# A change to a kernel

A Trainium2 kernel in Tile for eight cores. Each change is traced through the code before it is run; then its result is given, and at the end why.

## The inputs

From the reference program:

~~~python
D_MODEL = 1024
BATCH = 1
SEQ = 1024
DEPTH = 1
GRID_W = 64
CTX_LEN = 256
NA_HEADS = 8
NA_DH = 64
NA_W = NA_HEADS * NA_DH
NA_KH = 8
NA_KW = 16
GDN_HEADS = 4
GDN_DK = 128
GDN_DV = 128
GDN_W = GDN_HEADS * GDN_DV
GDN_QKV_W = 2 * GDN_HEADS * GDN_DK + GDN_W
GDN_CHUNK = 64
CONV_K = 5
ROPE_AXIS_DIM = GDN_DK // 2
ROPE_BASE = 10000.0
EPS = 1e-6
MIX_W = NA_W + GDN_W
IN_WIDTHS = (NA_W, NA_W, NA_W, NA_W, GDN_QKV_W, GDN_W, 2 * GDN_HEADS, 2 * GDN_HEADS)
IN_DIM = sum(IN_WIDTHS)
IN_SPLITS = tuple(int(s) for s in np.cumsum(IN_WIDTHS)[:-1])
kernel_name = 'hybrid_natten_gdn_diffusion_block'
_drawn_inputs = setup_float32
def setup_float32(seed: int = 0) -> dict:
    key = jax.random.key(0)
    ks = jax.random.split(key, 16)
    f32 = jnp.float32
    nrm = lambda kk, shape, s: jax.random.normal(kk, shape, f32) * s
    x = nrm(ks[0], (BATCH, SEQ, D_MODEL), 1.0)
    c = nrm(ks[1], (BATCH, D_MODEL), 1.0)
    ctx = nrm(ks[2], (BATCH, CTX_LEN, D_MODEL), 1.0)
    c_ctx = nrm(ks[3], (D_MODEL,), 1.0)
    w_ada = nrm(ks[4], (DEPTH, D_MODEL, 3 * D_MODEL), 0.5 * D_MODEL ** -0.5)
    b_ada = nrm(ks[5], (DEPTH, 3 * D_MODEL), 0.01)
    g_pre = 1.0 + nrm(ks[6], (DEPTH, D_MODEL), 0.02)
    g_post = 1.0 + nrm(ks[7], (DEPTH, D_MODEL), 0.02)
    w_in = nrm(ks[8], (DEPTH, D_MODEL, IN_DIM), D_MODEL ** -0.5)
    conv_w = nrm(ks[9], (DEPTH, CONV_K, GDN_QKV_W), CONV_K ** -0.5)
    rpb = nrm(ks[10], (DEPTH, NA_HEADS, 2 * NA_KH - 1, 2 * NA_KW - 1), 0.1)
    A_log = jnp.log(jax.random.uniform(ks[11], (DEPTH, 2, GDN_HEADS), f32, 1.0, 16.0))
    dt = jnp.exp(jax.random.uniform(ks[12], (DEPTH, 2, GDN_HEADS), f32,
                                    math.log(1e-3), math.log(1e-1)))
    dt_bias = dt + jnp.log(-jnp.expm1(-dt))
    gdn_norm_w = 1.0 + nrm(ks[13], (DEPTH, GDN_DV), 0.02)
    w_out = nrm(ks[14], (DEPTH, MIX_W, D_MODEL), MIX_W ** -0.5)
    return {'x': x, 'c': c, 'ctx': ctx, 'c_ctx': c_ctx, 'w_ada': w_ada, 'b_ada': b_ada,
            'g_pre': g_pre, 'g_post': g_post, 'w_in': w_in, 'conv_w': conv_w, 'rpb': rpb,
            'A_log': A_log, 'dt_bias': dt_bias, 'gdn_norm_w': gdn_norm_w, 'w_out': w_out}
def setup_float32(seed=0):
    import zlib
    import numpy as np
    out = dict(_drawn_inputs(seed))
    spreads = {}
    factors = {'b_ada': 4.821, 'g_pre': 6.551, 'g_post': 8.0, 'rpb': 8.0, 'gdn_norm_w': 8.0}
    for name, (base, spread) in spreads.items():
        noise = np.random.default_rng([zlib.crc32(name.encode()), seed]).standard_normal(out[name].shape)
        drawn = base * np.exp(spread * noise) if base else spread * noise
        out[name] = jnp.asarray(drawn.astype(out[name].dtype))
    for name, factor in factors.items():
        out[name] = (out[name] * factor).astype(out[name].dtype)
    return out
def setup_inputs():
    return {k: jnp.asarray(v).astype(jnp.bfloat16) for k, v in setup_float32(0).items()}
~~~

## The kernel

This version passes the check below. Parts that the changes do not touch are left out, as marked.

~~~python
import numpy as np
import ml_dtypes
from concourse import mybir
import concourse.bass as bass
from concourse.libnrt import get_dma_mask_from_physical, logical_to_physical_core_id
from concourse.kernels.custom_comms.mesh import (
    tile_mesh_allgather_device,
    tile_mesh_alltoall_device,
)
AF = mybir.ActivationFunctionType
ALU = mybir.AluOpType
AX = mybir.AxisListType
BF = mybir.dt.bfloat16
HF = mybir.dt.float16
F32 = mybir.dt.float32
NEG = -1.0e30
G8 = [list(range(8))]
KSET = [(0, 4), (0, 4), (0, 5), (1, 6), (2, 7), (3, 8), (4, 8), (4, 8)]
LEVELS = [1, 2, 4, 8, 16, 32, 64]
def input_shard_spec():
    a8 = ("core_a", "core_b", "hbm")
    return {"w_ada": (None, None, a8), "x": (None, a8, None), "ctx": (None, a8, None)}
def _bf(a):
    return np.ascontiguousarray(np.asarray(a, np.float32).astype(ml_dtypes.bfloat16))
def _hf(a):
    return np.ascontiguousarray(np.asarray(a, np.float32).astype(np.float16))
def _mkap(ap, dims):
    from concourse.ap import AP
    return AP(tensor=ap.tensor, offset=ap.offset, ap=dims)
def _peers(arm):
    base = arm.logical - arm.logical % 8
    def to(r):
        ph = logical_to_physical_core_id(base + r, arm.node_id_4)
        return ph % 8, get_dma_mask_from_physical(int(arm) % 128, ph)
    return arm.logical % 8, to
def _arrivals(arm):
    base = arm.logical - arm.logical % 8
    me = int(arm) % 128
    return sum(bin(get_dma_mask_from_physical(logical_to_physical_core_id(base + q, arm.node_id_4), me)).count("1") for q in range(8))
def _tables():
    t = {}
    eye = np.eye(128, dtype=np.float32)
    rev = eye[::-1].copy()
    dirc = np.zeros((2, 128, 2), np.float32)
    dirc[0, :, 1] = 1
# ... lines 46 to 53 left out
    C = np.concatenate([np.cos(ar), np.cos(ar), np.cos(ac), np.cos(ac)], 1)
    S = np.concatenate([-np.sin(ar), np.sin(ar), -np.sin(ac), np.sin(ac)], 1)
# ... lines 56 to 91 left out
def kernel(tc, ins, outs):
    nc = tc.nc
    out = outs[0]
    T = _tables()
    D = {k: nc.inline_tensor(v, name="tb_" + k) for k, v in T.items()}
    sy = nc.sync
    from contextlib import ExitStack
    with ExitStack() as es:
# ... lines 100 to 102 left out
        dp = es.enter_context(tc.tile_pool(name="dp", bufs=1, space=bass.MemoryType.DRAM))
        tmp = es.enter_context(tc.sbuf_pool(name="tmp", bufs=1))
        def bank(dt=F32, name="b"):
            return ps.tile([128, 512 if dt == F32 else 1024], dt, name=name, tag="b")
        def t_(shape, dt=HF, name=None, tag=None):
            return sb.tile(shape, dt, name=name, tag=tag or name)
# ... lines 109 to 138 left out
        pid_v = nc.vector.partition_id()
        dr_v = nc.vector.snap(pid_v % 2)
        pid_a = nc.scalar.partition_id()
        dr_a = nc.scalar.snap(pid_a % 2)
        pid_p = nc.gpsimd.partition_id()
        dr_p = nc.gpsimd.snap(pid_p % 2)
        pid_t = nc.tensor.partition_id()
        dr_t = nc.tensor.snap(pid_t % 2)
        hd_v = nc.vector.snap(pid_v // 2)
        bcol = nc.vector.snap(dr_v * 4 + pid_v // 2)
        wv = ins["w_in"][0].rearrange("(k p) n -> p k n", p=128)
        wg = t_([128, 8, 3, 128], BF, name="wg")
        alog = t_([128, 2], BF, name="alog")
        def ldg(s):
            sy.dma_start(out=wg[:, :, s, :], in_=wv[:, :, bass.ds(hd * 128 + (2048 + 512 * s), 128)])
        ldg(1)
        ldg(0)
# ... lines 156 to 158 left out
        nc.vector.memset(nhalf[:], -0.5)
        nc.vector.memset(ss[:, bass.ds(dr_v, 1)], 1.0)
        nc.vector.memset(ss[:, bass.ds(hd_v, 1)], 1.0)
        gg2 = t_([128, 42], F32, name="gg2")
        nc.vector.memset(gg2[:], 0.0)
# ... lines 164 to 172 left out
        scr = dp.tile([1, 640], BF, name="scr")
# ... lines 174 to 176 left out
        def warm(n, rhs):
            wm = bank(F32, "wm")
            w = rhs.shape[-1]
            for _ in range(n):
                last = nc.tensor.matmul(wm[:, 0:w], identb, rhs, start=True, stop=True)
            return last
# ... lines 183 to 187 left out
        def pt_(shape, name, dt=F32):
            return sb.tile(shape, dt, name=name)
        junk = tmp.tile([128, 1024], BF, name="junk", tag="junk", bufs=2)
        junk2 = tmp.tile([128, 1024], BF, name="junkb", tag="junk", bufs=2)
# ... lines 192 to 196 left out
        def rstd(r_, c_, n_):
            nc.vector.tensor_tensor(out=r_[:], in0=ss[0:n_, c_:c_ + 1], in1=ss[0:n_, c_ + 1:c_ + 2], op=ALU.add)
            nc.vector.tensor_scalar(out=r_[:], in0=r_[:], scalar1=1.0 / 1024, scalar2=1e-6, op0=ALU.mult, op1=ALU.add)
            return nc.gpsimd.tensor_tensor(out=r_[:], in0=r_[:], in1=nhalf[0:n_, 0:1], op=ALU.pow)
# ... lines 201 to 207 left out
        wm0 = bank(F32, "wm")
        nc.tensor.matmul(wm0[:, 0:128], identb, cb[:, bass.ds(dr_t * 128, 128)], start=True, stop=True)
        warm(2, cb[:])
        pX = [ps2.tile([128, 1024], F32, name=f"pX{i}", tag="na") for i in range(2)]
        def px_(k):
            return pX[k // 2 % 2][:, (k // 4 * 2 + k % 2) * 128:(k // 4 * 2 + k % 2) * 128 + 128]
# ... lines 214 to 220 left out
        for h in range(4):
            hv = pX[h % 2][:, h // 2 * 256:h // 2 * 256 + 256].rearrange("p (a b) -> p a b", a=2)
            hsl[h] = (nc.vector.tensor_copy if h % 2 else nc.scalar.copy)(out=hs[h][:], in_=hv)
        def send_h(cc, h):
            return cc.remote_dma_broadcast_einops(hT[h][:].rearrange("p r k c -> p r (k c)"), hs[h][:].rearrange("p k c -> p (k c)"),
                                                  remote_sem=cc.sems[h], repeat="R p f -> S p R f")
# ... lines 227 to 253 left out
        wtm = t_([128, 8, 208], BF, name="wtm")
        sy.dma_start(out=alog[:, 0:1], in_=ins["A_log"][0].rearrange("d h -> (d h)")[bass.ds(dr * 4 + hd, 1)].partition_broadcast(128))
        sy.dma_start(out=alog[:, 1:2], in_=ins["dt_bias"][0].rearrange("d h -> (d h)")[bass.ds(dr * 4 + hd, 1)].partition_broadcast(128))
        perm = t_([128, 128], name="perm")
        sy.dma_start(out=perm[:], in_=D["perm"][bass.ds(dr, 1)].rearrange("o p n -> (o p) n"))
        dirf = t_([128, 130], F32, name="dirf")
        sy.dma_start(out=dirf[:], in_=D["dirf"][bass.ds(dr, 1)].rearrange("o p n -> (o p) n"))
        permf = dirf[:, 0:128]
        with tc.issue_after(mpl.ins):
# ... lines 263 to 271 left out
        with tc.issue_after(msi.ins):
            cw = t_([128, 15], F32, name="cw")
            nc.vector.tensor_copy(out=cw[:].rearrange("p (s t o) -> p s t o", s=3, o=1), in_=cwp[:, 0:60].rearrange("p (t s h) -> p s t h", s=3, h=4)[:, :, :, bass.ds(hd_v, 1)])
            gps_ = pt_([128, 8], "gps_")
            nc.vector.tensor_copy(out=gps_[:], in_=gpp[:, 0:8])
# ... lines 277 to 289 left out
        nc.vector.tensor_tensor(out=madd[:], in0=mall[:].rearrange("p r (j v) -> p (r j) v", v=2),
                                in1=pvs[:, 16:40].unsqueeze(2).to_broadcast([128, 24, 2]), op=ALU.add)
        Gm = t_([128, 8, 2], F32, name="Gm")
        nc.vector.scalar_tensor_tensor(out=Gm[:], in0=madd[:, 8:16, :], scalar=1.0, in1=pvs[:, 40:48].unsqueeze(2).to_broadcast([128, 8, 2]),
                                       op0=ALU.add, op1=ALU.mult)
        shb = t_([128, 8], name="shb")
        nc.vector.tensor_copy(out=shb[:], in_=madd[:, 0:8, 0])
        wgs = t_([128, 8, 3, 128], name="wgs")
        def scaled(dst, src, k, eng):
            if eng == "v":
                return nc.vector.tensor_scalar(out=dst, in0=src, scalar1=Gm[:, k, 0:1], scalar2=None, op0=ALU.mult)
            if eng == "p":
                return nc.gpsimd.tensor_scalar(out=dst, in0=src, scalar1=Gm[:, k, 0:1], scalar2=None, op0=ALU.mult)
            return nc.scalar.activation(out=dst, in_=src, func=AF.Identity, scale=Gm[:, k, 0:1])
# ... lines 304 to 322 left out
        gnw = t_([128, 128], BF, name="gnw")
        wout = t_([128, 8, 1024], BF, name="wout")
        with tc.issue_after(trig.ins):
            nc.gpsimd.memset(ch[0:1, 0:1], 0.0)
            nc.gpsimd.memset(wtm[0:1, :, 192:193], 0.0)
            for w_ in (ropet, wtm, wqk, tri, gnw, wout, nmask, sel):
                nc.gpsimd.memset(w_[(slice(0, 1),) + (slice(None),) + (slice(0, 1),) * (len(w_.shape) - 2)], 0.0)
            nc.gpsimd.dma_start(out=scr[:, :], in_=zpad[:])
        sy.dma_start(out=ch[:], in_=D["ch"][:, :])
        rope = ropet[:].rearrange("p (t a c) -> p t a c", t=2, a=4)
        sy.dma_start(out=ropet[:], in_=D["rope"][bass.ds(dr, 1)].rearrange("o p n -> (o p) n"))
        sy.dma_start(out=wtm[:, :, 192:208], in_=wv[:, :, 4096:4112])
        sy.dma_start(out=wtm[:, :, 0:64], in_=wv[:, :, bass.ds(pid * 64 + 1024, 64)])
        sy.dma_start(out=wtm[:, :, 64:128], in_=wv[:, :, bass.ds(pid * 64 + 1536, 64)])
        sy.dma_start(out=wtm[:, :, 128:192], in_=wv[:, :, bass.ds(pid * 64 + 3584, 64)])
        sy.dma_start(out=wqk[:, :, 0:64], in_=wv[:, :, bass.ds(pid * 64, 64)])
        sy.dma_start(out=wqk[:, :, 64:128], in_=wv[:, :, bass.ds(pid * 64 + 512, 64)])
        sy.dma_start(out=tri[:], in_=D["tri"][:, :])
        sy.dma_start(out=gnw[:], in_=ins["gdn_norm_w"][0].partition_broadcast(128))
        rp = t_([15, 2, 31], BF, name="rp")
        sy.dma_start(out=rp[:, 0, :], in_=ins["rpb"][0, bass.ds(pid, 1)].rearrange("o a b -> (o a) b"))
        rv = rp[:, 0, 30:31]
        def rev_rp(aft):
            with tc.issue_after(aft.ins):
                nc.gpsimd.tensor_copy(out=rp[:, 1, :], in_=_mkap(rv, [list(rv.ap[0]), [-1, 31]]))
# ... lines 348 to 369 left out
        DT = [t_([128, 5, 128], name=f"DT{g}") for g in range(2)]
        lm5 = t_([128, 7, 5, 64], name="lm5")
        offd = t_([128, 128], name="offd")
        AU = [t_([128, 5, 128], name=f"AU{g}") for g in range(2)]
        def inits(aft):
            with tc.issue_after(aft.ins):
                for g in range(2):
                    nc.gpsimd.tensor_copy(out=Dm[g][:], in_=ident.unsqueeze(1).to_broadcast([128, 5, 128]))
                    nc.gpsimd.tensor_copy(out=DT[g][:], in_=ident.unsqueeze(1).to_broadcast([128, 5, 128]))
                for g in range(2):
                    pass
                nc.gpsimd.tensor_scalar(out=offd[:], in0=ident, scalar1=-1.0, scalar2=1.0, op0=ALU.mult, op1=ALU.add)
                for l in range(7):
                    nc.gpsimd.tensor_copy(out=lm5[:, l], in_=lmask[:, l:l + 1, :].to_broadcast([128, 5, 64]))
        O = t_([128, 14, 128], name="O")
        R = t_([128, 14, 128], name="R")
        OFF = (0, 4, 9)
        def chunk(s, n, d):
            if n < 2:
                return (O, R)[n][:, OFF[s] + 4, :]
            a = (n - 2) % 4
            return (O if n < 6 else R)[:, bass.ds(d * (3 - 2 * a) + a + OFF[s], 1), :].rearrange("p a b -> p (a b)")
        def QN(n, d):
            return chunk(0, n, d)
        ec = [0]
        def evac(out, in_):
            if ec[0] % 2 == 0:
                nc.scalar.copy(out=out, in_=in_)
            else:
                nc.vector.tensor_copy(out=out, in_=in_)
            ec[0] += 1
        def hx(k, lo, n):
            return hT[k // 2][:, lo:lo + n, k % 2, :]
        pbs = pt_([128, 3, 4], "pbs")
        def shift_rows(dst, w_, n):
            for k in range(8):
                nc.tensor.matmul(dst, w_(k), shb[:, k:k + 1].to_broadcast([128, n]), start=k == 0, stop=k == 7)
        def proj_own():
            pb = bank(F32, "pb")
            pj = {s: bank(F32, f"pj{s}") for s in (1, 0, 2)}
            for s in range(2):
                shift_rows(pb[:, 4 * s:4 * s + 4], lambda k: wg[:, k, s, :], 4)
            warm(2, cb[:])
            pjl = [None]
            def pj_(k, sl):
                for s in sl:
                    pjl[0] = nc.tensor.matmul(pj[s][:].rearrange("p (a b) -> p a b", b=128), wgs[:, k, s, :], hT[k // 2][:, bass.ds(dr_t * 4, 4), k % 2, :], start=k == 0, stop=k == 7)
            for k in range(2):
                pj_(k, (1, 0))
            with tc.issue_after(pjl[0].ins):
                shift_rows(pb[:, 8:12], lambda k: wg[:, k, 2, :], 4)
            for k in range(2):
                pj_(k, (2,))
# ... lines 423 to 426 left out
            for s in (1, 0, 2):
                if s:
                    nc.scalar.activation(out=rawx[:, s, 2:514], in_=pj[s][:], func=AF.Identity, bias=pbs[:, s, 0:1])
                else:
                    nc.vector.tensor_scalar(out=rawx[:, s, 2:514], in0=pj[s][:], scalar1=pbs[:, s, 0:1], scalar2=None, op0=ALU.add)
            return pjl[0]
        rawc = t_([128, 2, 132], name="rawc")
        def proj_c():
            pj = bank(F32, "pj")
            for s in (1, 2):
                for k in range(8):
                    nc.tensor.matmul(pj[:, (s - 1) * 132:s * 132], wg[:, k, s, :], hc[:, k, bass.ds(dr_t * 128, 132)], start=k == 0, stop=k == 7)
            return nc.vector.tensor_copy(out=rawc[:], in_=pj[:, 0:264].rearrange("p (s c) -> p s c", s=2))
        def conv(s):
            pc = bank(F32, "pc")
            for a in (1, 2, 0, 3):
                for tap in range(5):
                    nc.tensor.matmul(pc[:, a * 128:(a + 1) * 128], rawx[:, s, a * 128 + tap:a * 128 + tap + 128], wd[:, s * 5 + tap, :], start=tap == 0, stop=tap == 4)
            nc.scalar.activation(out=O[:, OFF[s]:OFF[s] + 4, :], in_=pc[:].rearrange("p (a b) -> p a b", b=128), func=AF.Silu)
        def conv_c():
            pc = bank(F32, "pcc")
            for s in (1, 2):
                for tap in range(5):
                    nc.tensor.matmul(pc[:, (s - 1) * 128:s * 128], rawc[:, s - 1, tap:tap + 128], wd[:, s * 5 + tap, :], start=tap == 0, stop=tap == 4)
            return nc.scalar.activation(out=O[:, 8:14:5, :], in_=pc[:, 0:256].rearrange("p (a b) -> p a b", b=128), func=AF.Silu)
        Bq = t_([128, 12, 128], BF, name="Bq")
        def Bn(h):
            d0, n = ((0, 4), (4, 3), (1, 5))[h]
            v = Brev[:, 2 * d0, 63:64]
            return _mkap(v, [list(v.ap[0]), [128, n], [64, 2], [-1, 64]])
        zs = t_([128, 8, 128], name="zs")
        def tokproj(n):
            pz = bank(F32, "pz")
            w = 64 if n < 2 else 192
            pzv = pz[:, 0:2 * w].rearrange("p (a c) -> p a c", a=2)
            for a in range(2):
                for k in range(8):
                    h = hc[:, k, a * 128 + 2:a * 128 + 130] if n < 2 else hT[k // 2][:, n + a - 2, k % 2, :]
                    nc.tensor.matmul(pz[:, a * w:(a + 1) * w], h, wtm[:, k, 0:w], start=k == 0, stop=k == 7)
            if n >= 2:
                zt = tmp.tile([128, 2, 128], F32, name="zt", tag="zt", bufs=1)
# ... lines 468 to 470 left out
        def baproj():
            wba = t_([128, 8, 2], name="wba")
            for c in range(2):
              with tc.issue_after(rwi.ins):
                nc.vector.tensor_copy(out=wba[:, :, c:c + 1], in_=wtm[:, :, bass.ds(bcol + (192 + 8 * c), 1)])
            yield
            pb = bank(F32, "pba")
            def part(lo, hi):
                for n in range(lo, hi):
                    for k in range(8):
                        h = hc[:, k, 128 * n + 2:128 * n + 130] if n < 2 else hT[k // 2][:, n - 2, k % 2, :]
                        nc.tensor.matmul(pb[:, 2 * n:2 * n + 2], h, wba[:, k, :], start=k == 0, stop=k == 7)
            part(0, 5)
# ... lines 484 to 495 left out
        def sumsq(src, dst, n, mul):
            for a in range(n):
                jk = tmp.tile([128, 128], HF, name="jk", tag="jk", bufs=2)
                nc.scalar.activation(out=jk[:], in_=src[:, a, :], func=AF.Square, accum_out=dst[:, a:a + 1])
            nc.vector.tensor_scalar(out=dst[:, 0:n], in0=dst[:, 0:n], scalar1=mul, scalar2=mul * 1e-6, op0=ALU.mult, op1=ALU.add)
            return nc.gpsimd.tensor_tensor(out=dst[:, 0:n], in0=dst[:, 0:n], in1=nhalf[:, 0:n], op=ALU.pow)
        def l2n(src, dst, n):
            for a in range(n):
                li = nc.vector.tensor_scalar(out=src[:, a, :], in0=src[:, a, :], scalar1=dst[:, a:a + 1], scalar2=None, op0=ALU.mult)
            return li
        def do_rope(xv):
            r1_ = tmp.tile([128, 4, 128], HF, name="r1_", tag="r1_", bufs=2)
            r2_ = tmp.tile([128, 4, 128], HF, name="r2_", tag="r2_", bufs=2)
            nc.vector.tensor_tensor(out=r1_[:], in0=xv, in1=rope[:, 0, :, :], op=ALU.mult)
            xw = xv.rearrange("p a (x h d) -> p (a x) h d", x=2, h=2)
            sw = rope[:, 1, :, :].rearrange("p a (x h d) -> p (a x) h d", x=2, h=2)
            rw = r2_[:].rearrange("p a (x h d) -> p (a x) h d", x=2, h=2)
            for h in range(2):
                nc.vector.tensor_tensor(out=rw[:, :, h, :], in0=xw[:, :, 1 - h, :], in1=sw[:, :, h, :], op=ALU.mult)
            nc.vector.tensor_tensor(out=xv, in0=r1_[:], in1=r2_[:], op=ALU.add)
# ... lines 516 to 519 left out
        def na_proj(g, part=None):
            n = 512 if g < 2 else 256
            if part != 1:
                npj[g] = bank(F32, "pj")
            pj = npj[g]
            for k in range(8) if part is None else range(4 * part, 4 * part + 4):
                if g < 2:
                    napl[0] = nc.tensor.matmul(pj[:].rearrange("p (a b) -> p a b", b=128), wqk[:, k, :], hx(k, 4 * g, 4), start=k == 0, stop=k == 7)
                else:
                    nc.tensor.matmul(pj[:, 0:256], wqk[:, k, :], hc[:, k, 2:258], start=k == 0, stop=k == 7)
            if part == 0:
                return
            if g < 2:
                nc.scalar.mul(out=qa[:, g * 512:g * 512 + n], in_=pj[0:64, 0:n], mul=-0.125)
            nc.vector.tensor_copy(out=ka[:, g * 512:g * 512 + n], in_=pj[64:128, 0:n])
# ... lines 535 to 550 left out
        for k in range(8):
# ... lines 552 to 556 left out
            elif e == "p":
                hkp = nc.gpsimd.tensor_scalar(out=hk, in0=hk, scalar1=Gm[:, k, 0:1], scalar2=madd[:, k, 0:1], op0=ALU.mult, op1=ALU.add)
            else:
                nc.scalar.activation(out=hk, in_=hk, func=AF.Identity, scale=Gm[:, k, 0:1], bias=madd[:, k, 0:1])
        rev_rp(hkp)
        sy.dma_start(out=scr[0, 48:48 + 465].rearrange("(a b) -> a b", b=31), in_=rp[:, 1, :])
        for a2 in range(2):
            src = _mkap(scr[0, 31 * (1 - a2):31 * (1 - a2) + 1], [[1, 64], [31, 14], [1, 64]])
            sy.dma_start(out=Brev[a2 * 64:(a2 + 1) * 64, :, :], in_=src)
        sy.dma_start(out=wout[:], in_=ins["w_out"][0].rearrange("(k p) n -> p k n", p=128))
        kqT = t_([128, 10, 2, 128], name="kqT", tag="wgs")
        kvp = t_([128, 10, 2, 128], name="kvp")
        kp, vp = kvp[:, :, 0, :], kvp[:, :, 1, :]
        def pqpp(lo, aft=None, cp=None):
            pq = bank(F32, "pq")
            w = 2 if lo else 1
            for n in (lo, lo + 1):
                c = (n - lo) * w * 128
# ... lines 575 to 577 left out
            def ev():
                (nc.scalar.copy if lo >= 6 else nc.vector.tensor_copy)(out=kqT[:, lo:lo + 2, 0:w, :], in_=pq[:, 0:w * 256].rearrange("p (a w b) -> p a w b", a=2, w=w))
            if aft is not None:
                with tc.issue_after(aft.ins):
                    ev()
            else:
                ev()
            pp_ = bank(F32, "pp")
            for n in (lo, lo + 1):
                c = (n - lo) * 256
                nc.tensor.matmul(pp_[:, c:c + 128], perm[:], chunk(1, n, dr_t), start=True, stop=True)
                nc.tensor.matmul(pp_[:, c + 128:c + 256], perm[:], chunk(2, n, dr_t), start=True, stop=True)
            (cp or nc.scalar.copy)(out=kvp[:, lo:lo + 2], in_=pp_[:].rearrange("p (a w b) -> p a w b", a=2, w=2))
        bap = baproj()
        next(bap)
# ... lines 593 to 615 left out
        def xmi(g, ls):
            for l in ls:
                xl = nc.gpsimd.tensor_copy(out=Xm[g][:, l], in_=ident.unsqueeze(1).to_broadcast([128, 5, 128]))
            return xl
        with tc.issue_after(ptrig.ins):
# ... lines 621 to 645 left out
        AQ = t_([128, 10, 2, 128], name="AQ", tag="AQ")
        dec = t_([128, 10, 128], name="dec", tag="xx0")
        def mk_AQ(n):
            pk = bank(F32, "pkk")
            w = 2 if n >= 2 else 1
            nc.tensor.matmul(pk[:, 0:w * 128], kqT[:, n, 0, :], kqT[:, n, 0:w, :].rearrange("p a b -> p (a b)"), start=True, stop=True)
            nc.vector.scalar_tensor_tensor(out=AQ[:, n, 0:w, :], in0=pk[:, 0:w * 128].rearrange("p (a b) -> p a b", b=128), scalar=beta[:, n:n + 1],
                                           in1=dec[:, n:n + 1, :].to_broadcast([128, w, 128]), op0=ALU.mult, op1=ALU.mult)
# ... lines 654 to 660 left out
        gz = t_([128, 4, 128], name="gz")
        agi = t_([128, 8, 128], name="agi", tag="agi")
        nm = pt_([128, 8], "nm")
        nmc = pt_([128, 8], "nmc")
        rcp = pt_([128, 8], "rcp")
        sums = pt_([128, 8], "sums")
        def na_geo(i):
            j0, j1 = KSET[i]
            nk = j1 - j0
            b0 = (j0 - i + 3) if i in (0, 1, 6, 7) else 7 + (j0 - i + 2)
            return j0, nk, b0, nk * 128 + 256
        Ps, PTs = {}, {}
        def na_S(i):
            j0, nk, b0, W = na_geo(i)
            pS = ps2.tile([128, 1024], F32, name="pSc", tag="na")
            qi = qa[:, i * 128:(i + 1) * 128]
            with tc.issue_after(nas[0].ins):
                nc.tensor.matmul(pS[:, nk * 128:W], qi, ka[:, 1024:1280], start=True, stop=True)
            nc.tensor.matmul(pS[:, 0:512], qi, ka[:, j0 * 128:j0 * 128 + 512], start=True, stop=True)
            if nk == 5:
                nc.tensor.matmul(pS[:, 512:640], qi, ka[:, j0 * 128 + 512:j0 * 128 + 640], start=True, stop=True)
            nc.vector.tensor_reduce(out=nmc[:, i:i + 1], in_=pS[:, nk * 128:W], axis=AX.X, op=ALU.min)
            nc.vector.tensor_tensor_reduce(out=pS[:, 0:nk * 128], in0=pS[:, 0:nk * 128], in1=Bq[:, b0:b0 + nk, :].rearrange("p a b -> p (a b)"),
                                           scale=1.0, scalar=nmc[:, i:i + 1], op0=ALU.add, op1=ALU.min, accum_out=nm[:, i:i + 1])
            P = tmp.tile([128, 896], HF, name="P", tag="P", bufs=2)
            nc.scalar.activation(out=P[:, 0:W], in_=pS[:, 0:W], func=AF.Exp, scale=-1.0, bias=nm[:, i:i + 1], accum_out=sums[:, i:i + 1])
            Ps[i] = P
        def na_T(i):
            j0, nk, b0, W = na_geo(i)
            pT = bank(HF, "pTt")
            for a in range(nk + 2):
                nc.tensor.transpose(pT[:, a * 128:(a + 1) * 128], Ps[i][:, a * 128:(a + 1) * 128], ident)
            PT = tmp.tile([128, 896], HF, name="PT", tag="PT", bufs=2)
            nc.scalar.copy(out=PT[:, 0:W], in_=pT[:, 0:W])
            PTs[i] = PT
        def na_O(i):
            j0, nk, b0, W = na_geo(i)
            PT = PTs[i]
            pO = bank(F32, "pO")
            vch = [j0 + a + 2 for a in range(nk)] + [0, 1]
            for a, vc in enumerate(vch):
                nc.tensor.matmul(pO[:, 0:64], PT[:, a * 128:(a + 1) * 128], Vaug[:, vc, :], start=a == 0, stop=a == nk + 1)
            nc.vector.reciprocal(out=rcp[:, i:i + 1], in_=sums[:, i:i + 1])
            nc.vector.scalar_tensor_tensor(out=ani[:, i:i + 1, 0:64], in0=pO[:, 0:64].unsqueeze(1), scalar=rcp[:, i:i + 1], in1=zs[:, i:i + 1, 0:64], op0=ALU.mult, op1=ALU.mult)
        def half(ap, b, par):
            return ap.rearrange("p (n t b) -> p t n b", t=2, b=b)[:, par]
        def halves(ap, b, par):
            return ap.rearrange("p a (n t b) -> p t (a n) b", t=2, b=b)[:, par]
        xml = [None]
        def unit(g):
            eng = nc.gpsimd if g else nc.vector
            with ExitStack() as e2:
                if not g:
                    e2.enter_context(tc.issue_after(xml[0].ins))
                eng.tensor_tensor(out=AU[g][:], in0=AQ[:, g * 5:g * 5 + 5, 0, :], in1=offd[:].unsqueeze(1).to_broadcast([128, 5, 128]), op=ALU.mult)
                return eng.tensor_tensor(out=AU[g][:], in0=AU[g][:], in1=ident.unsqueeze(1).to_broadcast([128, 5, 128]), op=ALU.add)
        def inv_X(l, b, g):
            px = bank(F32, "px")
            for a in range(5):
                nas[0] = nc.tensor.matmul(px[:, a * 64:(a + 1) * 64].rearrange("p (n b) -> p n b", b=b), AU[g][:, a, :] if l else AQ[:, g * 5 + a, 0, :], half(Dm[g][:, a, :], b, 0), start=True, stop=True)
            xml[0] = nc.vector.tensor_tensor(out=halves(Xm[g][:, l], b, 0), in0=px[:, 0:320].rearrange("p (n b) -> p n b", b=b),
                                    in1=lm5[:, l].rearrange("p a (n b) -> p (a n) b", b=b), op=ALU.mult)
        def inv_D(l, b, g):
            pd = bank(F32, "pdd")
            if l == 0:
                nc.tensor.matmul(pd[:, 0:320].rearrange("p (n b) -> p n b", b=b), ident, halves(Dm[g][:], b, 0), start=True, stop=False)
            for a in range(5):
                o = pd[:, a * 64:(a + 1) * 64].rearrange("p (n b) -> p n b", b=b)
                nc.tensor.matmul(o, DT[g][:, a, :], half(Xm[g][:, l, a, :], b, 0), start=l > 0, stop=l > 0 or a == 4)
            (nc.vector.tensor_copy if g and l == 6 else nc.scalar.copy)(out=halves(Dm[g][:], b, 0), in_=pd[:, 0:320].rearrange("p (n b) -> p n b", b=b))
            if l < 6:
                pe = bank(F32, "pe")
                if l == 0:
                    nc.tensor.matmul(pe[:, 0:320].rearrange("p (n b) -> p n b", b=b), ident, halves(DT[g][:], b, 1), start=True, stop=False)
                for a in range(5):
                    o = pe[:, a * 64:(a + 1) * 64].rearrange("p (n b) -> p n b", b=b)
                    nc.tensor.matmul(o, Xm[g][:, l, a, :], half(DT[g][:, a, :], b, 1), start=l > 0, stop=l > 0 or a == 4)
                if g:
                    nc.scalar.copy(out=halves(DT[g][:], b, 1), in_=pe[:, 0:320].rearrange("p (n b) -> p n b", b=b))
                else:
                    nc.vector.tensor_copy(out=halves(DT[g][:], b, 1), in_=pe[:, 0:320].rearrange("p (n b) -> p n b", b=b))
        Yt = t_([128, 10, 128], name="Yt", tag="wd")
        ZT = t_([128, 10, 128], name="ZT", tag="rawx")
        Mt = t_([128, 10, 128], name="Mt", tag="wada")
        QT = t_([128, 10, 128], name="QT")
        def yz1(lo, hi):
            p1 = bank(F32, "p1")
            for n in range(lo, hi):
                nc.tensor.matmul(p1[:, (n - lo) * 128:(n - lo + 1) * 128], Dm[n // 5][:, n % 5, :], bkd[:, n, :], start=True, stop=True)
            nc.scalar.copy(out=Yt[:, lo:hi, :], in_=v5(p1, 0, hi - lo))
            lx = max(lo, 2)
            if lx < hi:
                p3 = bank(F32, "p3")
                for n in range(lx, hi):
                    yl = nc.tensor.matmul(p3[:, (n - lx) * 128:(n - lx + 1) * 128], Dm[n // 5][:, n % 5, :], qkT[:, n, :], start=True, stop=True)
                nc.vector.tensor_copy(out=ZT[:, lx:hi, :], in_=v5(p3, 0, hi - lx))
                return yl
        def yz2(lo, hi):
            p2 = bank(F32, "p2")
            for n in range(lo, hi):
                nc.tensor.matmul(p2[:, (n - lo) * 128:(n - lo + 1) * 128], nkg[:, n, :], Yt[:, n, :], start=True, stop=True)
            nc.scalar.copy(out=Mt[:, lo:hi, :], in_=v5(p2, 0, hi - lo))
            lx = max(lo, 2)
            if lx < hi:
                p4 = bank(F32, "p4")
                for n in range(lx, hi):
                    o = p4[:, (n - lx) * 128:(n - lx + 1) * 128]
                    nc.tensor.matmul(o, nkg[:, n, :], ZT[:, n, :], start=True, stop=False)
                    nc.tensor.matmul(o, qd[:, n, :], perm[:], start=False, stop=True)
                (nc.scalar.copy if lo >= 5 else nc.vector.tensor_copy)(out=QT[:, lx:hi, :], in_=v5(p4, 0, hi - lx))
        St = [t_([128, 128], name=f"St{n}") for n in range(10)]
        def scan(n):
            if n < 9:
                pS = bank(F32, "pS")
                nc.tensor.matmul(pS[:, 0:128], Yt[:, n, :], vp[:, n, :], start=True, stop=n == 0)
                if n:
                    nc.tensor.matmul(pS[:, 0:128], Mt[:, n, :], St[n][:], start=False, stop=True)
                    nc.vector.scalar_tensor_tensor(out=St[n + 1][:], in0=St[n][:], scalar=gl[:, n:n + 1], in1=pS[:, 0:128], op0=ALU.mult, op1=ALU.add)
                else:
                    nc.vector.tensor_copy(out=St[n + 1][:], in_=pS[:, 0:128])
            if n >= 2:
                po = bank(F32, "po")
                nc.tensor.matmul(po[:, 0:128], ZT[:, n, :], vp[:, n, :], start=True, stop=False)
                sl = nc.tensor.matmul(po[:, 0:128], QT[:, n, :], St[n][:], start=False, stop=True)
                nc.scalar.copy(out=agi[:, bass.ds(dr_a * (7 - 2 * (n - 2)) + n - 2, 1), :], in_=po[:, 0:128].unsqueeze(1))
                return sl
        gp = bank(F32, "gp")
        nc.tensor.matmul(gp[0:42, 32:160], gg2[:], tri[:], start=True, stop=True)
        nc.tensor.matmul(gp[:, 0:10], tri[:], gg, start=True, stop=True)
        gpi2 = nc.tensor.matmul(gp[:, 16:26], ones_f[:], gg, start=True, stop=True)
        hl = t_([42, 128], name="hl")
        nc.vector.tensor_scalar(out=hl[:], in0=gp[0:42, 32:160], scalar1=1.0 / 16, scalar2=None, op0=ALU.mult)
        hli = nc.vector.scalar_tensor_tensor(out=hl[32:42, :], in0=gp[32:42, 32:160], scalar=1.0 / 16, in1=hl[32:42, :], op0=ALU.mult, op1=ALU.subtract)
        ngc = pt_([128, 10], "ngc")
        nc.vector.tensor_scalar(out=ngc[:], in0=gp[:, 0:10], scalar1=-1.0, scalar2=None, op0=ALU.mult)
        eg = pt_([128, 10], "eg")
        nc.scalar.activation(out=eg[:], in_=gp[:, 0:10], func=AF.Exp)
        gl = pt_([128, 10], "gl")
        nc.scalar.activation(out=gl[:], in_=gp[:, 16:26], func=AF.Exp)
        ek = pt_([128, 10], "ek")
        nc.vector.tensor_tensor(out=ek[:], in0=gp[:, 16:26], in1=ngc[:], op=ALU.add)
        nc.scalar.activation(out=ek[:], in_=ek[:], func=AF.Exp)
        kk2 = pt_([128, 10], "kk2")
        nc.vector.tensor_tensor(out=kk2[:], in0=ek[:], in1=beta[:], op=ALU.mult)
        kk3 = pt_([128, 10], "kk3")
        nc.vector.tensor_scalar(out=kk3[:], in0=eg[:], scalar1=-1.0, scalar2=None, op0=ALU.mult)
        def v5(p, lo, hi):
            return p[:, lo * 128:hi * 128].rearrange("p (a b) -> p a b", b=128)
        def mk_dec(lo, hi):
            pd = ps2.tile([128, 1024], F32, name="pd", tag="na")
            nc.tensor.matmul(v5(pd, 0, hi - lo), identb, negm.unsqueeze(1).to_broadcast([128, hi - lo, 128]), start=True, stop=False)
            for n in range(lo, hi):
                nc.tensor.matmul(pd[:, (n - lo) * 128:(n - lo + 1) * 128], sel[:, n * 128:(n + 1) * 128], hl[:], start=False, stop=n == hi - 1)
            for n in range(lo, hi):
                nc.scalar.activation(out=dec[:, n, :], in_=pd[:, (n - lo) * 128:(n - lo + 1) * 128], func=AF.Exp, bias=ngc[:, n:n + 1])
        nas = [gpi2]
        tokproj(6)
        mk_dec(0, 2)
        mk_dec(2, 5)
        pqpp(4)
        pqpp(0)
        egp = bank(F32, "egp")
        nc.tensor.matmul(egp[:, 0:10], permf, eg[:], start=True, stop=True)
        egn = pt_([128, 10], "egn")
        nc.vector.tensor_copy(out=egn[:], in_=egp[:, 0:10])
        def mk_bk(n):
            nc.gpsimd.tensor_scalar(out=bkd[:, n, :], in0=kp[:, n, :], scalar1=kk2[:, n:n + 1], scalar2=None, op0=ALU.mult)
            nc.gpsimd.tensor_scalar(out=nkg[:, n, :], in0=kp[:, n, :], scalar1=kk3[:, n:n + 1], scalar2=None, op0=ALU.mult)
        for n in range(5):
            mk_AQ(n)
        def second():
            for n in range(5, 10):
                mk_AQ(n)
            with tc.issue_after(xml_.ins):
                ui = unit(1)
            with tc.issue_after(ui.ins):
                xmi(1, (2,))
                xmi(0, (5,))
                xmi(1, (3,))
                xmi(0, (6,))
                xmi(1, (4, 5, 6))
                for n in range(10):
                    mk_bk(n)
        def mk_qd():
            for n in range(2, 10):
                nc.gpsimd.tensor_scalar(out=qd[:, n, :], in0=QN(n, dr_p), scalar1=egn[:, n:n + 1], scalar2=None, op0=ALU.mult)
        fill = {0: (lambda: (pqpp(6), pqpp(8)), lambda: (mk_dec(5, 7), mk_dec(7, 10), second())),
                1: (lambda: na_proj(0), lambda: na_proj(2)),
                2: (lambda: na_S(0), lambda: (tokproj(8), tokproj(0), gzc())),
                3: (lambda: na_S(1), lambda: (na_proj(1), na_T(0), mk_qd())),
                4: (lambda: na_S(2), lambda: (na_T(1), na_O(0))),
                5: (lambda: na_S(3), lambda: (na_T(2), na_O(1), gzx())),
                6: (lambda: na_S(4), lambda: (yz1(0, 3), yz1(3, 5), na_T(3), na_O(2))),
                7: (lambda: (yz2(0, 3), scan(0), yz2(3, 5)),
                    lambda: (scan(1), na_S(5), scan(2), na_T(4)))}
        def gzc():
            nc.gpsimd.tensor_scalar(out=gzi[:], in0=zs[:, :, 64:128], scalar1=0.5, scalar2=None, op0=ALU.mult)
        def gzx():
            tile_mesh_alltoall_device(tc, gzo[:], gzi[:], "R p S f -> S p R f", replica_groups=G8, stream="gz")
            nc.gpsimd.tensor_tensor(out=gz[:].rearrange("p h (t c) -> p h t c", t=2), in0=gzo[:].rearrange("p (h t) c -> p h t c", t=2),
                                    in1=gnw[:].rearrange("p (t c) -> p t c", t=2).unsqueeze(1).to_broadcast([128, 4, 2, 64]), op=ALU.mult)
        for t in range(8):
            if t < 7:
                inv_X(t, LEVELS[t], 0)
            if t == 0:
                unit(0)
            if t >= 1:
                inv_X(t - 1, LEVELS[t - 1], 1)
            fill[t][0]()
            if t < 7:
                inv_D(t, LEVELS[t], 0)
            if t >= 1:
                inv_D(t - 1, LEVELS[t - 1], 1)
            fill[t][1]()
        yz1(5, 7)
        scan(3)
        yz1(7, 10)
        na_O(3)
        scan(4)
        yz2(5, 7)
        na_S(6)
        na_T(5)
        scan(5)
        yz2(7, 10)
        na_O(4)
        scan(6)
        na_S(7)
        scan(7)
        na_T(6)
        na_O(5)
        scan(8)
        na_T(7)
        scan(9)
        na_O(6)
        na_O(7)
        gdg = t_([128, 8, 128], name="gdg")
        for k in range(8):
            nc.vector.tensor_scalar(out=gdg[:, k, :], in0=identb, scalar1=ggc[:, k:k + 1], scalar2=None, op0=ALU.mult)
        grow = t_([128, 1024], F32, name="grow")
        for h in range(2):
            pg = bank(F32, "pg")
            nc.tensor.matmul(pg[:, :], ones_b[:], gdg[:, 4 * h:4 * h + 4, :].rearrange("p a b -> p (a b)"), start=True, stop=True)
            nc.vector.tensor_copy(out=grow[:, h * 512:(h + 1) * 512], in_=pg[:, :])
        mixT = t_([128, 4, 128], name="mixT", tag="PdX")
        mixG = [t_([128, 2, 128], name=f"mixG{i}") for i in range(2)]
        py = [ps2.tile([128, 1024], F32, name=f"py{i}", tag="na") for i in range(2)]
        def out_na(h, m):
            nc.tensor.matmul(py[h][:, 0:512], mixT[:, m, :], wout[:, m, h * 512:(h + 1) * 512], start=m == 0, stop=False)
        warm(7, wout[:, 0, 0:512])
        sq = pt_([128, 1], "sq")
        nc.scalar.activation(out=sq[:], in_=agi[:, 7, 0:1], func=AF.Square)
        nc.scalar.activation(out=sq[:], in_=sq[:], func=AF.Sqrt)
        ago = t_([128, 8, 128], name="ago")
        tile_mesh_alltoall_device(tc, ago[:], agi[:], "R p S f -> S p R f", replica_groups=G8, stream="gdn")
        ano = t_([128, 8, 64], name="ano")
        tile_mesh_alltoall_device(tc, ano[:], ani[:], "R p S f -> S p R f", replica_groups=G8, stream="na")
        po = [bank(F32, f"pog{i}") for i in range(2)]
        for i in range(2):
            for h in (2 * i, 2 * i + 1):
                o = po[i][:, h % 2 * 128:h % 2 * 128 + 128]
                nc.tensor.matmul(o, ident[:], ago[:, 2 * h, :], start=True, stop=False)
                nc.tensor.matmul(o, rev[:], ago[:, 2 * h + 1, :], start=False, stop=True)
        pmx = bank(HF, "pmx")
        for m in range(4):
            nc.tensor.transpose(pmx[0:64, m * 128:(m + 1) * 128], ano[:, 2 * m, 0:64], ident[:])
            nc.tensor.transpose(pmx[64:128, m * 128:(m + 1) * 128], ano[:, 2 * m + 1, 0:64], ident[:])
        nc.vector.tensor_copy(out=mixT[:], in_=pmx[:, 0:512].rearrange("p (a b) -> p a b", b=128))
        for h in range(2):
            for m in range(4):
                out_na(h, m)
        sso = [pt_([128, 2], f"sso{i}") for i in range(2)]
        rso = [pt_([128, 2], f"rso{i}") for i in range(2)]
        mg = [t_([128, 2, 128], name=f"mg{i}") for i in range(2)]
        dg = [t_([128, 2, 128], name=f"dg{i}") for i in range(2)]
        def gate(i):
            nc.vector.tensor_tensor(out=mg[i][:], in0=po[i][:, 0:256].rearrange("p (a b) -> p a b", b=128), in1=gz[:, 2 * i:2 * i + 2, :], op=ALU.mult)
        gate(1)
        for i in range(2):
            for h in range(2):
                jk = tmp.tile([128, 128], HF, name="jko", tag="jk", bufs=2)
                nc.scalar.activation(out=jk[:], in_=po[i][:, h * 128:(h + 1) * 128], func=AF.Square, accum_out=sso[i][:, h:h + 1])
            nc.scalar.activation(out=rso[i][:], in_=sso[i][:], func=AF.Sqrt, scale=1.0 / 128, bias=epsc[:, 0:1])
            if i == 0:
                gate(0)
            nc.vector.reciprocal(out=rso[i][:], in_=rso[i][:])
            for h in range(2):
                nc.vector.tensor_scalar(out=dg[i][:, h, :], in0=ident, scalar1=rso[i][:, h:h + 1], scalar2=None, op0=ALU.mult)
        for i in range(2):
            pmg = bank(F32, "pmg")
            for h in range(2):
                nc.tensor.matmul(pmg[:, h * 128:(h + 1) * 128], mg[i][:, h, :], dg[i][:, h, :], start=True, stop=True)
            if i:
                nc.vector.tensor_copy(out=mixG[1][:], in_=pmg[:, 0:256].rearrange("p (a b) -> p a b", b=128))
            else:
                nc.scalar.copy(out=mixG[0][:], in_=pmg[:, 0:256].rearrange("p (a b) -> p a b", b=128))
        ssy = pt_([128, 2], "ssy")
        for h in range(2):
            for m in range(4):
                nc.tensor.matmul(py[h][:, 0:512], mixG[m // 2][:, m % 2, :], wout[:, 4 + m, h * 512:(h + 1) * 512], start=False, stop=m == 3)
        for h in range(2):
            junk = tmp.tile([128, 1024], BF, name="junk3", tag="junk", bufs=2)
            nc.scalar.activation(out=junk[:, 0:512], in_=py[h][:, 0:512], func=AF.Square, accum_out=ssy[:, h:h + 1])
            if h == 0:
                b0 = pt_([128, 1], "b0")
                nc.vector.tensor_scalar(out=b0[:], in0=ssy[:, 0:1], scalar1=1.0 / 1024, scalar2=1e-6, op0=ALU.mult, op1=ALU.add)
        rsy = pt_([128, 1], "rsy")
        nc.scalar.activation(out=rsy[:], in_=ssy[:, 1:2], func=AF.Sqrt, scale=1.0 / 1024, bias=b0[:, 0:1])
        nc.vector.reciprocal(out=rsy[:], in_=rsy[:])
        NP = 4
        resb = [t_([128, 1024 // NP], BF, name=f"resb{c}") for c in range(NP)]
        fin = [t_([128, 8, 1024 // NP], BF, name=f"fin{c}", tag=f"hT{c}") for c in range(NP)]
        for c in range(NP):
            cs = slice(c * (1024 // NP), (c + 1) * (1024 // NP))
            res = tmp.tile([128, 1024 // NP], HF, name="res", tag="res", bufs=1)
            rl = nc.vector.scalar_tensor_tensor(out=res[:], in0=py[c // 2][:, c % 2 * 256:c % 2 * 256 + 256], scalar=rsy[:, 0:1], in1=grow[:, cs], op0=ALU.mult, op1=ALU.mult)
            rl = nc.vector.tensor_tensor(out=resb[c][:], in0=res[:], in1=xt[:, cs], op=ALU.add)
        with tc.collective(replica_groups=G8, sems=NP, stream="fin", shared_outs=[f[:] for f in fin]) as cc:
            for arm in tc.SwitchCoreId([mybir.EngineType.Pool], n=512):
                r, to = _peers(arm)
                pp, mm = to(0)
                for c in range(NP):
                    cc.remote_dma(fin[c][:, r, :], resb[c][:], remote_sem=cc.sems[c], pid=pp, routing_id=arm.pa.rid, dma_engine_mask=mm)
                if r == 0:
                    for c in range(NP):
                        cc.wait_inc(cc.sems[c], _arrivals(arm), acquire=[fin[c][:]])
        with tc.If(pid == 0):
            for c in range(NP):
                nc.sync.dma_start(out=out[0].rearrange("(r p) f -> p r f", p=128)[:, :, c * (1024 // NP):(c + 1) * (1024 // NP)], in_=fin[c][:])
~~~

## The check

Each version is built for the chip and then run in the instruction-level simulator with its race detector on. The run must end, and the outputs must be finite and agree with the reference within bounds. A version can fail by a data race, a semaphore race, a deadlock, NaN or inf, wrong values, a read of memory that it has not written, or a refusal by the build. The simulator fills memory that was never written with NaN and refuses most reads of bytes that still belong to an earlier tile. Tile gives a tile its slot at its first write; tiles of one tag take their slots in the order in which the code first writes them, while other ready work may be reordered; a deadlock over slots is found when the kernel is built. The race detector takes semaphore waits and drains, with what follows from them, as order. Queue order serves between TensorE's matmuls and transposes, except in the row-tile case below; on another engine it does not order a compute instruction's write after an earlier compute instruction's read, whatever the distance. It also counts as data races, when nothing orders them, two engines on one PSUM bank and 32-partition quadrant, reads included; two matmuls from different row tiles of one tiling mode into one bank and quadrant; and two Pool instructions in which different Q7 cores both read or both write the same 16 partitions, the cores being counted from each operand's start partition. A wait on an engine's compute instruction covers its earlier compute instructions. Most reads of SBUF or PSUM bytes last written under another tensor's name are refused, padding included.

## Change 1, to the kernel above

~~~diff
--- before.py
+++ after.py
@@ -782,7 +782,10 @@
                 po = bank(F32, "po")
                 nc.tensor.matmul(po[:, 0:128], ZT[:, n, :], vp[:, n, :], start=True, stop=False)
                 sl = nc.tensor.matmul(po[:, 0:128], QT[:, n, :], St[n][:], start=False, stop=True)
-                nc.scalar.copy(out=agi[:, bass.ds(dr_a * (7 - 2 * (n - 2)) + n - 2, 1), :], in_=po[:, 0:128].unsqueeze(1))
+                if n % 2:
+                    nc.vector.tensor_copy(out=agi[:, bass.ds(dr_v * (7 - 2 * (n - 2)) + n - 2, 1), :], in_=po[:, 0:128].unsqueeze(1))
+                else:
+                    nc.scalar.copy(out=agi[:, bass.ds(dr_a * (7 - 2 * (n - 2)) + n - 2, 1), :], in_=po[:, 0:128].unsqueeze(1))
                 return sl
         gp = bank(F32, "gp")
         nc.tensor.matmul(gp[0:42, 32:160], gg2[:], tri[:], start=True, stop=True)
@@ -850,9 +853,9 @@
                 3: (lambda: na_S(1), lambda: (na_proj(1), na_T(0), mk_qd())),
                 4: (lambda: na_S(2), lambda: (na_T(1), na_O(0))),
                 5: (lambda: na_S(3), lambda: (na_T(2), na_O(1), gzx())),
-                6: (lambda: na_S(4), lambda: (yz1(0, 3), yz1(3, 5), na_T(3), na_O(2))),
-                7: (lambda: (yz2(0, 3), scan(0), yz2(3, 5)),
-                    lambda: (scan(1), na_S(5), scan(2), na_T(4)))}
+                6: (lambda: na_S(4), lambda: (yz1(0, 3), yz1(3, 5))),
+                7: (lambda: (yz2(0, 3), na_T(3), scan(0)),
+                    lambda: (na_O(2), yz2(3, 5), scan(1), yz1(5, 7)))}
         def gzc():
             nc.gpsimd.tensor_scalar(out=gzi[:], in0=zs[:, :, 64:128], scalar1=0.5, scalar2=None, op0=ALU.mult)
         def gzx():
@@ -872,16 +875,18 @@
             if t >= 1:
                 inv_D(t - 1, LEVELS[t - 1], 1)
             fill[t][1]()
-        yz1(5, 7)
+        na_S(5)
+        yz1(7, 10)
+        scan(2)
+        na_T(4)
+        na_O(3)
         scan(3)
-        yz1(7, 10)
-        na_O(3)
+        yz2(5, 7)
         scan(4)
-        yz2(5, 7)
         na_S(6)
+        yz2(7, 10)
+        scan(5)
         na_T(5)
-        scan(5)
-        yz2(7, 10)
         na_O(4)
         scan(6)
         na_S(7)
@@ -905,7 +910,7 @@
         mixG = [t_([128, 2, 128], name=f"mixG{i}") for i in range(2)]
         py = [ps2.tile([128, 1024], F32, name=f"py{i}", tag="na") for i in range(2)]
         def out_na(h, m):
-            nc.tensor.matmul(py[h][:, 0:512], mixT[:, m, :], wout[:, m, h * 512:(h + 1) * 512], start=m == 0, stop=False)
+            return nc.tensor.matmul(py[h][:, 0:512], mixT[:, m, :], wout[:, m, h * 512:(h + 1) * 512], start=m == 0, stop=False)
         warm(7, wout[:, 0, 0:512])
         sq = pt_([128, 1], "sq")
         nc.scalar.activation(out=sq[:], in_=agi[:, 7, 0:1], func=AF.Square)
@@ -924,10 +929,8 @@
         for m in range(4):
             nc.tensor.transpose(pmx[0:64, m * 128:(m + 1) * 128], ano[:, 2 * m, 0:64], ident[:])
             nc.tensor.transpose(pmx[64:128, m * 128:(m + 1) * 128], ano[:, 2 * m + 1, 0:64], ident[:])
-        nc.vector.tensor_copy(out=mixT[:], in_=pmx[:, 0:512].rearrange("p (a b) -> p a b", b=128))
-        for h in range(2):
-            for m in range(4):
-                out_na(h, m)
+        for m in range(4):
+            nl = out_na(0, m)
         sso = [pt_([128, 2], f"sso{i}") for i in range(2)]
         rso = [pt_([128, 2], f"rso{i}") for i in range(2)]
         mg = [t_([128, 2, 128], name=f"mg{i}") for i in range(2)]
@@ -935,20 +938,23 @@
         def gate(i):
             nc.vector.tensor_tensor(out=mg[i][:], in0=po[i][:, 0:256].rearrange("p (a b) -> p a b", b=128), in1=gz[:, 2 * i:2 * i + 2, :], op=ALU.mult)
         gate(1)
+        nc.vector.tensor_copy(out=mixT[:], in_=pmx[:, 0:512].rearrange("p (a b) -> p a b", b=128))
+        gate(0)
         for i in range(2):
             for h in range(2):
                 jk = tmp.tile([128, 128], HF, name="jko", tag="jk", bufs=2)
                 nc.scalar.activation(out=jk[:], in_=po[i][:, h * 128:(h + 1) * 128], func=AF.Square, accum_out=sso[i][:, h:h + 1])
             nc.scalar.activation(out=rso[i][:], in_=sso[i][:], func=AF.Sqrt, scale=1.0 / 128, bias=epsc[:, 0:1])
-            if i == 0:
-                gate(0)
             nc.vector.reciprocal(out=rso[i][:], in_=rso[i][:])
             for h in range(2):
                 nc.vector.tensor_scalar(out=dg[i][:, h, :], in0=ident, scalar1=rso[i][:, h:h + 1], scalar2=None, op0=ALU.mult)
         for i in range(2):
             pmg = bank(F32, "pmg")
             for h in range(2):
-                nc.tensor.matmul(pmg[:, h * 128:(h + 1) * 128], mg[i][:, h, :], dg[i][:, h, :], start=True, stop=True)
+                nl = nc.tensor.matmul(pmg[:, h * 128:(h + 1) * 128], mg[i][:, h, :], dg[i][:, h, :], start=True, stop=True)
+            if i == 0:
+                for m in range(4):
+                    nl = out_na(1, m)
             if i:
                 nc.vector.tensor_copy(out=mixG[1][:], in_=pmg[:, 0:256].rearrange("p (a b) -> p a b", b=128))
             else:
~~~

### Trace

1. The diff, hunk by hunk.
   - `scan`: odd `n` evacuates `po` with `nc.vector.tensor_copy` at a `dr_v` index into `agi`; even `n` keeps ScalarE and `dr_a`.
   - `fill[6]`, `fill[7]`: `na_T(3)`, `na_O(2)`, `scan(1)`, `yz2(3, 5)` and `yz1(5, 7)` move. This touches tags `P`, `PT`, `b`, and tiles `Yt`, `ZT`, `Mt`, `QT`.
   - The tail after the loop is reordered: `na_S(5)`, `yz1(7, 10)`, `scan(2)`, `na_T(4)` and so on.
   - `out_na` returns its instruction.
   - The `mixT` copy leaves its place after the transposes; only `out_na(0, m)` remains there.
   - The `mixT` copy is written again after `gate(1)`; `gate(0)` moves ahead of the Square loop.
   - `out_na(1, m)` moves behind the first pair of `pmg` matmuls.

2. Does the VectorE copy in `scan` hit the right slot, on a legal operand? `dr_v` is snapped from `nc.vector.partition_id()`, so the register belongs to the issuing engine. For n=2 the index is `dr*7 + 0`, on ScalarE. For n=3 it is `dr*5 + 1`, on VectorE: 1 or 6. For n=9 it is `dr*(-7) + 7`: 7 or 0. For dr=0 the slots are 0..7, for dr=1 they are 7..0, so all eight are written once. The source is one fp32 PSUM tensor and the output is fp16 in SBUF, which VectorE may do. The two engines write `agi` through register offsets; Tile derives the semaphores from tile accesses. The `po` bank is read by one engine per `n`, after the TensorE group. Nothing wrong in this place.

3. Do the inverse and the chain still come in order? At t=7 the code runs `inv_X(6, 64, 1)`, then `yz2(0, 3)`, `na_T(3)`, `scan(0)`, then `inv_D(6, 64, 1)`, then `na_O(2)`, `yz2(3, 5)`, `scan(1)`, `yz1(5, 7)`.
   - `yz1(5, 7)` reads `Dm[1]` at n=5 and 6. The last write of `Dm[1]` is `inv_D(6, ..., 1)`, which precedes `fill[7][1]`.
   - `scan(1)` reads `Mt[1]`, from `yz2(0, 3)`, and `St[1]`, from `scan(0)`.
   - `scan(2)` reads `ZT[2]` from `yz1(0, 3)` and `QT[2]` from `yz2(0, 3)`.
   - `scan(3)` reads `Mt[3]` from `yz2(3, 5)`.
   - `scan(5)` reads `Mt[5]` and `QT[5]`: `yz2(5, 7)` stands two calls earlier, and its `Yt[5]` comes from `yz1(5, 7)`.
   - `scan(7)` follows `yz2(7, 10)`, which follows `yz1(7, 10)`.
   Each producer is written ahead of its consumer.

4. Can tags `P` and `PT`, two slots each, lock up?
   - `P`: `na_S(3)` and `na_S(4)` hold both slots. `na_T(3)` releases the first before `na_S(5)` writes. `na_T(4)` precedes `na_S(6)`, and `na_T(5)` precedes `na_S(7)`.
   - `PT`: `na_T(2)` and `na_T(3)` hold both slots. `na_O(2)` precedes `na_T(4)`, `na_O(3)` precedes `na_T(5)`, `na_O(4)` precedes `na_T(6)`, and `na_O(5)` precedes `na_T(7)`.
   Every third tile finds its slot's readers already in the program, so no cycle arises here.

5. Do the `py` accumulations survive being split? `py[0]` takes `[:, 0:512]` F32, one full 2 KiB bank, and `py[1]` another tile and so another bank. `out_na(0, 0)` starts group 0; `out_na(1, 0)` starts group 1 later. The `mixG` matmuls, `start=False`, follow both, and `stop=m == 3` ends them. The Trainium skill's PSUM page says a first matmul clears bits only over its own bank and the quadrants written, so the `pmg` groups in between, in other banks, leave the `py` bits alone.

6. Who writes `mixT` before the first `out_na` reads it? The tile is made by `mixT = t_([128, 4, 128], name="mixT", tag="PdX")`. It is a fresh tile, and making it writes nothing. Every printed mention of the name:
   - the read, in `out_na`: `mixT[:, m, :]` as the stationary operand;
   - the only write: `nc.vector.tensor_copy(out=mixT[:], in_=pmx[:, 0:512]...)`.
   In the new text the order is: eight transposes into `pmx`; `for m in range(4): nl = out_na(0, m)`; the `sso`, `rso`, `mg`, `dg` allocations; `gate(1)`; then the copy into `mixT`; then `gate(0)`. So out_na(0, 0), (0, 1), (0, 2) and (0, 3) all stand ahead of the write.

7. Might Tile's reordering rescue this? Dependencies come from the access history in traced order. A read traced before a write gives a write-after-read edge: the copy must wait for the four matmuls, not the reverse. No `issue_after` surrounds the calls, and `nl` is assigned and never used. The scheduler may therefore not pull the copy ahead.

8. Could an earlier tenant legitimise the bytes? The tag `PdX` suggests that another tile shares the slot; its lines are not printed. Whatever it holds lies under another tensor's name, and these matmuls' read of bytes last written under another name is refused. If the slot never had a tenant, the bytes are NaN fill. A slot is also given at the first write, so when the four matmuls are traced `mixT` does not yet own one. All three cases are the same fault: a read of a tile without contents. Its earliest form could be a refusal at build or a slot cycle, but nothing printed points to that form rather than the read itself.

9. The remaining places. `out_na(1, m)` comes after the copy in the text, so its read of `mixT` is a true read-after-write. `gate(0)` reads `po[0]` and `gz[:, 0:2, :]`, which were complete before. `gate(0)` on VectorE and the Square on ScalarE both read the bank of `po[0]`; this pair existed around the old position as well, and Tile's bank tracker serialises two engines on one bank within a tensor. `jk` rotates as before. None of these adds a fault.

10. Weighing. The one fault found holds on every schedule: `out_na(0, 0..3)` consumes `mixT` before its only write, and the write is pinned behind those reads. Wrong values or NaN in `py[0]` would be a consequence, but the read is met first. The forecast is a refused read of memory that was not written under this tile's name, with a build-time slot failure as the lesser possibility.

Verdict before the run: it reads memory that it has not written, or goes out of bounds (chance of passing: 2 in 100).

### Result

The version read memory that it had not written, or went out of bounds.

~~~text
concourse.bass_interp.WorkerFailure: Worker process crashed during simulation: 1 (exit code 1), 2 (exit code 1), 3 (exit code 1), 4 (exit code 1), 5 (exit code 1), 6 (exit code 1), 7 (exit code 1), 8 (exit code 1)
Worker 1 raised RuntimeError: Attempt to read data for sbuf tensor mixT_2819 (id: 173) accessed memory that's potentially conflicting with
- PdX_180 (line 108, id: 35)
(The other workers' errors are in this exception's `raised`, and on stderr.)
~~~

## Trying a fix

Step 6 found this fault. The message's `mixT_2819` is the tile `out_na(0, m)` reads, and `PdX_180` is the conflicting earlier tile. The copy must precede those reads; moving the four calls behind it keeps the change's `gate(1)`, copy, `gate(0)` order.

~~~diff
--- before.py
+++ after.py
@@ -930,6 +930,4 @@
             nc.tensor.transpose(pmx[0:64, m * 128:(m + 1) * 128], ano[:, 2 * m, 0:64], ident[:])
             nc.tensor.transpose(pmx[64:128, m * 128:(m + 1) * 128], ano[:, 2 * m + 1, 0:64], ident[:])
-        for m in range(4):
-            nl = out_na(0, m)
         sso = [pt_([128, 2], f"sso{i}") for i in range(2)]
         rso = [pt_([128, 2], f"rso{i}") for i in range(2)]
@@ -940,4 +938,6 @@
         gate(1)
         nc.vector.tensor_copy(out=mixT[:], in_=pmx[:, 0:512].rearrange("p (a b) -> p a b", b=128))
+        for m in range(4):
+            nl = out_na(0, m)
         gate(0)
         for i in range(2):
~~~

The copy fills `mixT` and gives it its slot before any `out_na` reads it, so Tile orders the matmuls behind it. No tile, bank or count is added, and `py[0]` is still first written ahead of `py[1]`. What remains is a fault the crash hid, in the reordered tail or in `scan`'s VectorE writes to `agi`; steps 2 to 5 find none, so a pass is likely. Chance of passing: 88 in 100.

The patched version passed the check.

The pass confirms that the four `out_na(0, m)` calls read `mixT` properly once they follow its copy, and that the check finds no second fault in the reordered tail or in the VectorE writes to `agi`; the version was not run on a chip. The patch cures the fault and adds no order beyond the read's own need. It gives up only the early place of those four matmuls. No hunk was tested alone.

## Why change 1 failed

The rule that decides is the check's own: most reads of bytes last written under another tensor's name are refused, and these matmuls' read of `mixT` is one of them. In the kernel before the change the copy stood ahead of all eight `out_na` calls, which protected the reads.

A chip would be harmed too (not run): by the code's order, `py[0]` would be accumulated from the slot's old bytes, and `ssy` and `rsy` would carry the error into every output column.

The trace in hindsight. The forecast was right. Step 6 decided it, and step 7 closed the escape by reordering.

One slip, in step 3: "`yz2(5, 7)` stands two calls earlier" than `scan(5)`. The new order is `yz2(5, 7)`, `scan(4)`, `na_S(6)`, `yz2(7, 10)`, `scan(5)`, so it stands four calls earlier; the order it argued for still holds.

Step 8 left three forms open because the `PdX` tenant is in left-out lines. The message settles it: an earlier tile's bytes lay there, so neither NaN fill nor a slot failure at build came first.

To carry over. When a change moves a copy that is a tile's only write, list every read of that tile and check that each still stands after it in the code; under Tile a read traced first makes the write wait.
